# A change to a kernel

A Trainium2 kernel in raw Bass. Each change is traced through the code before it is run; then its result is given, and at the end why.

## The inputs

From the reference program:

~~~python
D_MODEL = 2048
BATCH = 1
SEQ = 256
DEPTH = 2
CHUNK = 64
N_MIXERS = 2
N_LAYERS_A = (DEPTH + 1) // 2
N_LAYERS_B = DEPTH // 2
FOX_HEADS = 16
FOX_HEAD_DIM = D_MODEL // FOX_HEADS
FOX_QKV = FOX_HEADS * FOX_HEAD_DIM
FOX_IN = 3 * FOX_QKV + FOX_HEADS
FOX_Q_BLOCK = 128
FOX_FORGET_BIAS = 3.0
SWA_Q_HEADS = 32
SWA_KV_HEADS = 4
SWA_HEAD_DIM = D_MODEL // SWA_Q_HEADS
SWA_Q = SWA_Q_HEADS * SWA_HEAD_DIM
SWA_KV = SWA_KV_HEADS * SWA_HEAD_DIM
SWA_IN = SWA_Q + 2 * SWA_KV
SWA_WINDOW = 128
SWA_WIN_CHUNKS = SWA_WINDOW // CHUNK
ROPE_THETA = 10000.0
D_FF = 11 * D_MODEL // 4
CONV_WIDTH = 3
EPS = 1e-6
kernel_name = "fox_swa_sink_convglu_hybrid"
_drawn_inputs = setup_inputs
def setup_inputs(seed: int = 0) -> dict:
    key = jax.random.key(seed)
    ks = jax.random.split(key, 17)
    def normal(k, shape, scale):
        return jax.random.normal(k, shape, jnp.float32) * scale
    out_scale = (2 * DEPTH) ** -0.5
    return {
        "x": normal(ks[0], (BATCH, SEQ, D_MODEL), 1.0),
        "attn_norm": 1.0 + normal(ks[1], (DEPTH, D_MODEL), 0.1),
        "ffn_norm": 1.0 + normal(ks[2], (DEPTH, D_MODEL), 0.1),
        "fox_w_in": normal(ks[3], (N_LAYERS_A, D_MODEL, FOX_IN), D_MODEL ** -0.5),
        "fox_f_bias": FOX_FORGET_BIAS + normal(ks[4], (N_LAYERS_A, FOX_HEADS), 0.5),
        "fox_q_norm": 1.0 + normal(ks[5], (N_LAYERS_A, FOX_HEAD_DIM), 0.1),
        "fox_k_norm": 1.0 + normal(ks[6], (N_LAYERS_A, FOX_HEAD_DIM), 0.1),
        "fox_w_out": normal(ks[7], (N_LAYERS_A, FOX_QKV, D_MODEL), FOX_QKV ** -0.5 * out_scale),
        "swa_w_in": normal(ks[8], (N_LAYERS_B, D_MODEL, SWA_IN), D_MODEL ** -0.5),
        "swa_q_norm": 1.0 + normal(ks[9], (N_LAYERS_B, SWA_HEAD_DIM), 0.1),
        "swa_k_norm": 1.0 + normal(ks[10], (N_LAYERS_B, SWA_HEAD_DIM), 0.1),
        "swa_sinks": normal(ks[11], (N_LAYERS_B, SWA_Q_HEADS), 0.5),
        "swa_w_out": normal(ks[12], (N_LAYERS_B, SWA_Q, D_MODEL), SWA_Q ** -0.5 * out_scale),
        "ffn_w_up": normal(ks[13], (DEPTH, D_MODEL, 2 * D_FF), D_MODEL ** -0.5),
        "ffn_conv_w": normal(ks[14], (DEPTH, CONV_WIDTH, D_FF), CONV_WIDTH ** -0.5),
        "ffn_conv_b": normal(ks[15], (DEPTH, D_FF), 0.02),
        "ffn_w_down": normal(ks[16], (DEPTH, D_FF, D_MODEL), D_FF ** -0.5 * out_scale),
    }
def setup_inputs(seed=0):
    import zlib
    import numpy as np
    out = dict(_drawn_inputs(seed))
    spreads = {}
    factors = {'fox_q_norm': 3.259,
     'fox_k_norm': 3.726,
     'swa_q_norm': 7.133,
     'swa_k_norm': 7.045,
     'swa_sinks': 8.0,
     'ffn_conv_b': 6.973}
    for name, (base, spread) in spreads.items():
        noise = np.random.default_rng([zlib.crc32(name.encode()), seed]).standard_normal(out[name].shape)
        drawn = base * np.exp(spread * noise) if base else spread * noise
        out[name] = __import__('jax').numpy.asarray(drawn.astype(out[name].dtype))
    for name, factor in factors.items():
        out[name] = (out[name] * factor).astype(out[name].dtype)
    return out
~~~

## The kernel

This version passes the check below. Parts that the changes do not touch are left out, as marked.

~~~python
from contextlib import ExitStack
import numpy as np
import concourse.bass as bass
from concourse import mybir
F32 = mybir.dt.float32
F32R = mybir.dt.float32r
ACT = mybir.ActivationFunctionType
ALU = mybir.AluOpType
AX_X = mybir.AxisListType.X
P = 128
D = 2048
T = 256
TT = T // P
KT = D // P
FF = 11 * D // 4
FT = FF // P
LAYERS = 2
# ... lines 18 to 20 left out
SWA_H, SWA_KV, SWA_D = 32, 4, 64
# ... lines 22 to 26 left out
RAW = 4
UNIT = 1024
GROUP4 = 8
DOWN_UNITS = FT // 2
UP_GROUPS = FF // 512
OUT_UNITS = KT * D // UNIT
U_FOX = 0
F_AT = 8
U_FOX_OUT = U_FOX + 24 * FOX_GROUPS + 2
U_FFN = [U_FOX_OUT + OUT_UNITS, 0]
U_SWA = U_FFN[0] + 2 * GROUP4 * UP_GROUPS + 4 * DOWN_UNITS
SWA_CHUNKS = 5
# ... lines 39 to 75 stand in the diff
    parts["ident"] = np.eye(P)
    parts["causal"] = np.where(i[:, None] >= i[None, :], 0.0, NEG)
    half = SWA_D // 2
    j = np.arange(SWA_D)
    inv = np.float32(10000.0) ** (-np.arange(half, dtype=np.float32) / np.float32(half))
    ang = np.arange(T, dtype=np.float32)[:, None] * inv.astype(np.float32)[j % half][None, :]
# ... lines 82 to 84 left out
    at, cols = {}, 0
    for name, a in parts.items():
        at[name] = (cols, cols + a.shape[1])
        cols += a.shape[1]
    return np.concatenate([a.astype(np.float32) for a in parts.values()], axis=1), at
def trunk(nc, x, attn_norm, ffn_norm, fox_w_in, fox_f_bias, fox_q_norm, fox_k_norm, fox_w_out,
          swa_w_in, swa_q_norm, swa_k_norm, swa_sinks, swa_w_out, ffn_w_up, ffn_conv_w,
# ... lines 92 to 97 stand in the diff
            return ctx.enter_context(nc.semaphore(name))
        place = [nc.sbuf_base + (-nc.sbuf_base) % 512]
        def sb(name, shape, dt=F32, at=None):
            size = int(np.prod(shape[1:])) * 4
            size += -size % 32
            if at is None:
                at = place[0]
                place[0] += size
# ... lines 106 to 112 stand in the diff
        gains = sb("gains", [P, 2 * LAYERS, KT])
        conv = sb("conv", [P, LAYERS, 4, FT])
        eps = sb("eps", [P, 1])
        rln = sb("rln", [P, T])
        rbc = sb("rbc", [P, T])
        rcol = sb("rcol", [P, TT])
# ... lines 119 to 141 stand in the diff
        inr = [region]
        place[0] = region + FT * 2 * T * 4
        def rg(name, shape, dt=F32):
            size = int(np.prod(shape[1:])) * 4
            size += -size % 32
            inr[0] += size
            assert inr[0] <= region + FT * 2 * T * 4
# ... lines 149 to 194 left out
        lss = rg("lss", [P, 4, 4])
        rls = rg("rls", [P, 4, 4])
        nsk = rg("nsk", [P, SWA_GROUPS, 2])
# ... lines 198 to 203 stand in the diff
        w_land = [sem(f"w_land{s}") for s in range(RAW)]
        x_land = [sem(f"x_land{q}") for q in range(4)]
        i_land = sem("i_land")
# ... lines 207 to 210 left out
        hi_ready = sem("hi_ready")
        lo_ready = sem("lo_ready")
        unit_done = sem("unit_done")
# ... lines 214 to 220 left out
        a_ss = sem("a_ss")
# ... lines 222 to 286 left out
        v_gate = sem("v_gate")
        v_gr = sem("v_gr")
        v_yr = sem("v_yr")
        v_tap = sem("v_tap")
        a_silu = sem("a_silu")
        a_u = sem("a_u")
        v_up = sem("v_up")
        v_gu = sem("v_gu")
        a_gh = sem("a_gh")
# ... lines 296 to 305 stand in the diff
        a_ev = sem("a_ev")
        v_e = sem("v_e")
        def rows(w, k0, kk, c0, cc):
            return w[k0 * P:(k0 + kk) * P, c0:c0 + cc].rearrange("(k p) c -> p k c", p=P)
# ... lines 310 to 314 left out
        FOX_ORDER = [(g, j) for g in range(4) for j in range(8)]
        SWA_ORDER = [(g, j) for js in ((0, 1, 2, 3, 4), (5,), (6, 7)) for g in (0, 1) for j in js] + FOX_ORDER[16:]
# ... lines 317 to 320 left out
        def fox_plan():
            steps = []
            for p in range(FOX_GROUPS + 1):
# ... lines 324 to 341 left out
                first = {0: [("xt", 0, 1), ("prep", 0, 3), ("ss", 0, 2)], 1: [("xt", 0, 2), ("ss", 0, 3)], 3: [("xt", 0, 3)],
# ... lines 343 to 357 left out
        def swa_plan():
            steps = []
            for slot in range(8 * SWA_CHUNKS + SWA_OUT_EARLY):
                before, after = [], []
                for m in range(SWA_GROUPS):
                    c, i = m // 2 + 1, m % 2
                    at = slot - (8 * c + (13 if c in (2, 3) else 12) + (4 if c < SWA_CHUNKS - 1 else 2) * i)
# ... lines 365 to 368 left out
                c, at = divmod(slot - 7, 8)
# ... lines 370 to 387 left out
        def border_steps(units, n, last):
            steps, waiting = [], None
            for u, kind, g, j in units:
# ... lines 391 to 393 left out
                if n <= 3 and waiting is not None:
                    steps += [("xt", n, waiting), ("prep", n, waiting)]
                    waiting = None
                if n <= 3 and j == last:
                    steps.append(("ss", n, g))
                    waiting = g
            return steps
        def out_plan(base, first, n):
            order = FOX_ORDER if n == 1 else SWA_ORDER
# ... lines 403 to 435 stand in the diff
            return 6 if n % 2 and n > 1 else 7
        def pt_bank(n):
            return 6 + n % 2
# ... lines 439 to 465 left out
        def _(sp):
            def load(u, src, slot):
                n = src.shape[1]
                if not isinstance(u, int) or u >= RAW:
                    sp.wait_ge(lo_ready, u - RAW + 1)
                sp.dma_start(raw[slot][:, :].rearrange("p (k c) -> p k c", k=n), src)\
                    .then_inc(w_land[slot], 16)
# ... lines 473 to 475 left out
            for q, units in enumerate(((0, 1), (2, 3), (4,), (5,))):
                for t in range(TT):
                    c = slice(512 * q, 512 * q + 512)
                    sp.dma_start(xk[:, t, c], x[0, t * P:(t + 1) * P, c]).then_inc(x_land[q], 16)
# ... lines 480 to 482 left out
            sp.dma_start(grow[:, 2:4, :], ffn_norm.rearrange("l (k p) -> k l p", p=P)).then_inc(c_land, 16)
            for l in range(LAYERS):
                sp.dma_start(small[:, 4 * l:4 * l + 3, :], ffn_conv_w[l].rearrange("j (f p) -> f j p", p=P)).then_inc(c_land, 16)
                sp.dma_start(small[:, 4 * l + 3, :], ffn_conv_b[l].rearrange("(f p) -> f p", p=P)).then_inc(c_land, 16)
            for p in range(FOX_GROUPS):
                for j in range(24):
                    if p == 0 and j < 6:
                        continue
                    if p == 0 and j == F_AT:
                        for i in range(2):
                            load(U_FOX + F_AT + i, rows(fox_in, 8 * i, 8, F0, P), (U_FOX + F_AT + i) % RAW)
                        for dst, src in ((mask[:, 0:P], cs("causal")),
                                         (qg0[:, :], fox_q_norm[0].rearrange("(p a) -> p a", a=1)),
                                         (kg[:, :], fox_k_norm[0].rearrange("(p a) -> p a", a=1))):
                            sp.dma_start(dst, src).then_inc(f_land, 16)
                        sp.wait_ge(v_set, 4)
                        sp.dma_start(fb[112:128, :], fox_f_bias[0].rearrange("(p a) -> p a", a=1)).then_inc(f_land, 16)
                    if p == 1 and j == 0:
                        sp.dma_start(gq[:, :], swa_q_norm[0].partition_broadcast(P)).then_inc(s_land, 16)
                        sp.dma_start(gk[:, :], swa_k_norm[0].partition_broadcast(P)).then_inc(s_land, 16)
                        sp.dma_start(sinks[:, :], swa_sinks[0].partition_broadcast(P)).then_inc(s_land, 16)
                    fox_load(p, j)
            for n in range(OUT_UNITS):
# ... lines 506 to 520 stand in the diff
            for n in range(8 * SWA_CHUNKS):
                c0 = 512 * (n // 8 - 1) if n >= 8 else D
                load(U_SWA + n, rows(swa_in, 2 * (n % 8), 2, c0, 512), (U_SWA + n) % RAW)
            for n, (g, j) in enumerate(SWA_ORDER):
                load(U_SWA_OUT + n, rows(swa_w_out[0], 2 * j, 2, 512 * g, 512), (U_SWA_OUT + n) % RAW)
            ffn_loads(1)
            for q in range(4):
                if q < 3:
                    sp.wait_ge(v_x, x_after(4, q))
                for t in range(TT):
                    if q == 3:
                        sp.wait_ge(v_out, t + 1)
                    c = slice(512 * q, 512 * q + 512)
                    sp.dma_start(out[0, t * P:(t + 1) * P, c], xk[:, t, c]).then_inc(o_land, 16)
            sp.wait_ge(o_land, 8 * 16)
        @block.scalar
        def _(act):
            cs = lambda name: consts[:, col[name][0]:col[name][1]]
# ... lines 539 to 541 left out
            def conv_hi(u, slot):
                act.wait_ge(w_land[slot], 16 * (u // RAW + 1))
                if u >= RAW:
# ... lines 545 to 552 stand in the diff
                    return
                act.activation(whi[slot][:, :], raw[slot][:, :], ACT.Copy).then_inc(hi_ready, 1)
            def conv_hi_loop(layer, first, step, i, j):
                u0 = first + j
                act.wait_ge(w_land[u0 % RAW], (step // RAW * 16) * i + 16 * (u0 // RAW + 1))
                act.wait_ge(up_hi, step * i + (step * UP_GROUPS * layer + j + 1))
                act.activation(whi[u0 % RAW][:, :], raw[u0 % RAW][:, :], ACT.Copy).then_inc(hi_ready, 1)
            def square_x(n, g):
                c = slice(512 * g, 512 * g + 512)
                if n:
                    act.wait_ge(v_x, x_after(n, g))
                else:
                    act.wait_ge(x_land[g], TT * 16)
                if 4 * n + g:
# ... lines 567 to 572 stand in the diff
            def prep(n, g, part=range(4)):
                for q in part:
                    k = 4 * g + q
                    if q % 2 == 0:
                        act.wait_ge(p_xt, 8 * n + k // 2 + 1)
                    act.activation(hs[:, k, 0, :], ps[:, xt_banks(n, g) + q // 2, T * (q % 2):T * (q % 2) + T], ACT.Copy,
# ... lines 579 to 585 left out
            def step(s):
                kind, n = s[0], s[1]
                if kind == "unit":
                    if n + RAW < U_END:
                        conv_hi(n + RAW, (n + RAW) % RAW)
                elif kind == "ss":
                    square_x(n, s[2])
                elif kind == "prep":
                    prep(n, s[2])
                elif kind == "stats":
                    stats(n)
# ... lines 597 to 608 stand in the diff
                    act.wait_ge(a_rlc, n // 2 + 1)
                    act.activation(rcol[:, :], rlc[:, :], ACT.Exp, scale=-0.5).then_inc(a_rc, 1)
                elif kind == "f1":
                    act.wait_ge(unit_done, U_FOX + F_AT + 2)
                    act.wait_ge(f_land, 4 * 16)
                    act.activation(fe[96:128, :], ps[0:32, 6, 0:T], ACT.Copy)
                    act.activation(fz[96:128, :], ps[96:128, 6, 0:T], ACT.Copy).then_inc(a_fz, 1)
# ... lines 616 to 629 left out
                elif kind == "sq":
                    m = n
                    b = group_bank("QK"[m % 2], m // 2)
                    act.wait_ge(unit_done, fox_unit(24 * (m // 2) + 8 * (m % 2) + 7) + 1)
                    act.wait_ge(a_rc, 1)
                    act.wait_ge(a_ss, 4)
# ... lines 636 to 718 left out
                elif kind == "PT":
# ... lines 720 to 722 left out
                    act.activation(pT[:, n % 4, :], ps[:, pt_bank(n), 0:3 * P], ACT.Copy).then_inc(a_pt, 1)
                elif kind == "oh":
                    act.wait_ge(p_pv, n + 1)
                    act.activation(oT[:, n, 0, :], ps[:, head_bank(n), 0:T], ACT.Copy).then_inc(a_oh, 1)
# ... lines 727 to 739 left out
                elif kind == "PT2":
# ... lines 741 to 743 left out
                    act.activation(pTs[:, n % 2, :, :], ps[:, 6, :].rearrange("p (e r) -> p e r", e=4),
                                   ACT.Copy).then_inc(s_ptc, 1)
                elif kind == "oh2":
                    act.wait_ge(s_pv, n + 1)
                    act.activation(out_half(n, 0), out_acc(n), ACT.Copy).then_inc(s_oh, 1)
            def ffn(layer):
                base, it0 = U_FFN[layer], UP_GROUPS * layer
                def up_group(i, first):
                    for j in range(16):
                        conv_hi_loop(layer, base + RAW, 16, i, j)
                        if first and j == 0:
                            prep(2 * layer + 1, 3)
# ... lines 756 to 761 stand in the diff
                            act.activation(gbuf[:, :, 2:T + 2], ps[:, 0:4, 0:T], ACT.Copy).then_inc(a_g, 1)
                        if j == 11:
                            act.wait_ge(v_tap, 3 * i + (3 * it0 + 4))
                            act.activation(ybuf[:, :, :], ybuf[:, :, :], ACT.Silu).then_inc(a_silu, 1)
# ... lines 766 to 771 stand in the diff
                up_group(0, True)
                with act.Fori(1, UP_GROUPS) as i:
                    up_group(i, False)
# ... lines 775 to 795 left out
        def _(pool):
            pool.wait_ge(unit_done, U_SWA)
            pool.memset(prs[:, :, 0:2, CHUNK:P], 0.0).then_inc(g_zero, 1)
        @block.vector
        def _(dve):
            tt = dve.tensor_tensor
            def conv_lo(u):
                slot = u % RAW
                dve.wait_ge(hi_ready, u + 1)
                if U_FOX + F_AT <= u < U_FOX + F_AT + 2:
                    cols = lambda buf, c: buf[slot][:, :].rearrange("p (k c) -> p k c", c=P)[:, :, c:c + FOX_H]
                    tt(cols(whi, FOX_H), cols(raw, P - FOX_H), cols(whi, P - FOX_H).bitcast(F32), ALU.subtract).then_inc(lo_ready, 1)
                    return
                kind, m = seven_kind(u)
# ... lines 810 to 835 stand in the diff
                c1, c2 = (slice(512 * g, 512 * g + 512) for g in (2 * c, 2 * c + 1))
                if part == 0:
                    dve.wait_ge(unit_done, u + 1)
                    dve.wait_ge(a_ev, e0 // 7 + 1)
                    tt(tsum[:, 0, :], tsum[:, 0, :], q(4), ALU.subtract).then_inc(v_e, 1)
                    tt(xk[:, 0, c1], xk[:, 0, c1], q(4), ALU.add).then_inc(v_e, 1)
                    dve.wait_ge(v_e, e0 + 1)
                    tt(tsum[:, 1, :], tsum[:, 0, :], q(5), ALU.add).then_inc(v_e, 1)
                    tt(xk[:, 1, c1], xk[:, 1, c1], q(7), ALU.add).then_inc(v_e, 1)
                else:
                    dve.wait_ge(v_e, e0 + 3)
                    tt(xk[:, :, c2], xk[:, :, c2], tsum[:, 1:2, :].to_broadcast([P, TT, 512]), ALU.add).then_inc(v_e, 1)
                    dve.wait_ge(v_e, e0 + 4)
                    tt(xk[:, 1, c1], xk[:, 1, c1], tsum[:, 0, :], ALU.subtract).then_inc(v_e, 1)
                    dve.wait_ge(v_e, e0 + 5)
                    tt(xk[:, 1, c2], xk[:, 1, c2], q(7), ALU.subtract).then_inc(v_e, 1)
            def conv_lo_loop(first, step_, i, j):
                u0 = first + j
                slot = u0 % RAW
                dve.wait_ge(hi_ready, step_ * i + (u0 + 1))
                dve.wait_ge(unit_done, step_ * i + (u0 - RAW + 1))
                tt(wlo[slot][:, :], raw[slot][:, :], whi[slot][:, :].bitcast(F32), ALU.subtract).then_inc(lo_ready, 1)
            def residual(n, g, u):
                b = group_bank(("o", "d", "s", "d")[n - 1], g)
                c = slice(512 * g, 512 * g + 512)
                if n % 2 == 0:
                    dve.wait_ge(v_e, 7 * (2 * (n // 2 - 1) + g // 2 + 1))
                if n == 4 and g == 3:
                    for t in range(TT):
                        dve.wait_ge(p_half if t == 0 else unit_done, 1 if t == 0 else u + 1)
                        tt(xk[:, t, c], xk[:, t, c], ps[:, b + t, :], ALU.add).then_inc(v_out, 1)
                else:
                    dve.wait_ge(unit_done, u + 1)
                    tt(xk[:, :, c], xk[:, :, c], ps[:, b:b + 2, :], ALU.add).then_inc(v_x, 1)
            def prep(n, g, part=range(4)):
                for q in part:
                    k = 4 * g + q
                    if q % 2 == 0:
                        dve.wait_ge(a_hh, KT * n + k + 2)
                    dve.scalar_tensor_tensor(hs[:, k, 1, :], ps[:, xt_banks(n, g) + q // 2, T * (q % 2):T * (q % 2) + T],
                                             gains[:, GAIN[n], k:k + 1], hs[:, k, 0, :].bitcast(F32),
                                             ALU.mult, ALU.subtract).then_inc(v_hl, 1)
            def step(s):
                kind, n = s[0], s[1]
                if kind == "unit":
                    if n + RAW < U_END:
                        conv_lo(n + RAW)
                elif kind == "res":
# ... lines 884 to 908 stand in the diff
                    dve.wait_ge(p_tab, 2)
                    dve.tensor_copy(gains[:, 2:4, :], ps[:, 6, 8 * FT:8 * FT + 2 * KT].rearrange("p (n k) -> p n k", k=KT))
                    dve.tensor_copy(conv[:, :, :, :], ps[:, 6, 0:8 * FT].rearrange("p (l w f) -> p l w f", l=LAYERS, w=4)).then_inc(v_tab, 1)
                elif kind == "sum":
                    dve.wait_ge(a_ss, 4 * n + 4)
                    dve.reduce_sum(ssum[:, :], ssp[:, :, :], AX_X).then_inc(v_ss, 1)
                elif kind == "f1":
                    r = slice(96, 128)
                    dve.wait_ge(a_fz, 1)
                    tt(fz[r, :], fz[r, :], ps[r, 6, T:2 * T], ALU.add).then_inc(v_f, 1)
                    dve.wait_ge(v_f, 1)
                    tt(fz[r, :], fz[r, :], fe[r, :], ALU.add).then_inc(v_f, 1)
# ... lines 921 to 925 left out
                    dve.tensor_scalar(fz[r, :], fz[r, :], fb[r, 0:1], None, ALU.add).then_inc(v_f, 1)
# ... lines 927 to 969 left out
                elif kind == "rot":
                    half = SWA_D // 2
# ... lines 972 to 1001 left out
                elif kind == "wr1":
                    h, half, i = swa_tile(n), SWA_D // 2, 2 if n else 0
# ... lines 1004 to 1036 left out
                elif kind == "oh":
                    dve.wait_ge(a_oh, n + 1)
                    tt(oT[:, n, 1, :], ps[:, head_bank(n), 0:T], oT[:, n, 0, :].bitcast(F32), ALU.subtract).then_inc(v_ol, 1)
                elif kind == "S2":
# ... lines 1041 to 1052 left out
                    tt(four(sds), four(nms), skip, ALU.subtract).then_inc(s_sd, 1)
                elif kind == "pn2":
                    r = n % 4
                    dve.wait_ge(s_ex, n + 1)
                    tt(lss[:, r, :], lss[:, r, :], ess[:, r, :], ALU.add).then_inc(s_l, 1)
# ... lines 1058 to 1060 left out
                    tt(prs[:, r, :, :], prs[:, r, :, :], rls[:, r, :, None].to_broadcast([P, 4, P]), ALU.mult).then_inc(s_pn, 1)
                elif kind == "oh2":
                    dve.wait_ge(s_oh, n + 1)
                    tt(out_half(n, 1), out_acc(n), out_half(n, 0).bitcast(F32), ALU.subtract).then_inc(s_ol, 1)
            def ffn(layer):
                base, it0 = U_FFN[layer], UP_GROUPS * layer
                rms4 = rbc[:, None, :].to_broadcast([P, 4, T])
                def up_group(i, first):
                    for j in range(16):
                        conv_lo_loop(base + RAW, 16, i, j)
                        if first and j == 0:
# ... lines 1072 to 1077 stand in the diff
                            dve.wait_ge(v_gate, i + (it0 + 2))
                            dve.wait_ge(a_r, stats_no(2 * layer + 1))
                            tt(gbuf[:, :, 2:T + 2], gbuf[:, :, 2:T + 2], rms4, ALU.mult).then_inc(v_gr, 1)
                            dve.wait_ge(v_gr, i + (it0 + 1))
                            taps = conv[:, layer, :, :].rearrange("p w (i f) -> p w i f", f=4)
                        if 7 <= j < 10:
                            w = j - 7
                            if w:
                                dve.wait_ge(v_tap, 3 * i + (3 * it0 + w + 1))
# ... lines 1087 to 1093 left out
                            last.then_inc(v_tap, 1)
                        if j == 13:
                            dve.wait_ge(a_silu, i + (it0 + 1))
                            tt(ybuf[:, :, :], ybuf[:, :, :], rms4, ALU.mult).then_inc(v_yr, 1)
                        if j == 15:
                            dve.wait_ge(a_u, i + (it0 + 1))
                            tt(hf[:, :, :], hf[:, :, :], ps[:, 4:8, T:2 * T], ALU.add).then_inc(v_up, 1)
                            dve.wait_ge(v_up, i + (it0 + 2))
                            dve.wait_ge(v_yr, i + (it0 + 1))
                            tt(hf[:, :, :], hf[:, :, :], ybuf[:, :, :], ALU.mult).then_inc(v_gu, 1)
                            dve.wait_ge(a_gh, i + (it0 + 1))
                            tt(gs[:, i, :, 1, :], hf[:, :, :], gs[:, i, :, 0, :].bitcast(F32), ALU.subtract).then_inc(v_glo, 1)
                if layer:
                    dve.memset(gbuf[:, :, 0:2], 0.0)
                up_group(0, True)
                with dve.Fori(1, UP_GROUPS) as i:
                    up_group(i, False)
# ... lines 1111 to 1118 stand in the diff
            dve.wait_ge(v_set, 4)
            dve.wait_ge(p_tab, 1)
            dve.tensor_copy(gains[:, 0:2, :], ps[:, 2, 0:2 * KT].rearrange("p (n k) -> p n k", k=KT)).then_inc(v_tab, 1)
            prep(0, 0, (0, 1))
            conv_lo(0)
            prep(0, 0, (2, 3))
# ... lines 1125 to 1136 left out
        def _(pe):
            def mm_hi(slot, kj, f, width, moving, bank, first, last=False):
                c = (kj * width + f) * P
                return pe.matmul(ps[:, bank, :], whi[slot][:, c:c + P], moving.rearrange("p h t -> p (h t)"),
                                 start=first, stop=last)
            def mm_lo(slot, kj, f, width, moving, bank, last):
                c = (kj * width + f) * P
                return pe.matmul(ps[:, bank, 0:T], wlo[slot][:, c:c + P], moving[:, 0, :], start=False, stop=last)
            def mm_x(slot, w, kj, src, h, t, bank, first, last):
                return pe.matmul(ps[:, bank + t, :], src[:, h, t * P:(t + 1) * P], w[slot][:, 512 * kj:512 * kj + 512],
                                 start=first, stop=last)
# ... lines 1148 to 1159 stand in the diff
                    return pe.matmul(ps[:, bank, :], x(0), lo, start=False, stop=stop)
                pe.wait_ge(hi_ready, u + 1)
# ... lines 1162 to 1189 stand in the diff
                    free_group(s)
                for k in (2 * j, 2 * j + 1):
                    if kind == "o" and u < U_FFN[0]:
                        if g == 0:
# ... lines 1194 to 1197 left out
                    elif kind == "W" and g == 0:
                        pe.wait_ge(v_hl, 2 * KT + k + 1)
                    elif kind == "Q" and g == 0:
                        pe.wait_ge(v_hl, k + 1)
                    elif kind == "d" and g == 0:
                        pe.wait_ge(v_glo, UP_GROUPS * (0 if u < U_SWA else 1) + k // 4 + 2)
                if u == U_END - 1:
                    pe.wait_ge(lo_ready, u + 1)
                    for t in range(TT):
# ... lines 1207 to 1211 left out
                        last.then_inc(unit_done if t else p_half, 1)
                    return
                pe.wait_ge(hi_ready, u + 1)
# ... lines 1215 to 1225 left out
            def free_group(s):
                _, u, kind, g, j = s
# ... lines 1228 to 1277 left out
            def unit(s):
                _, u, kind, g, j = s
# ... lines 1280 to 1283 left out
                slot, b = u % RAW, proj_banks(u)
# ... lines 1285 to 1291 left out
            def step(s):
# ... lines 1293 to 1357 left out
                elif kind == "S2":
# ... lines 1359 to 1362 left out
                    for c in range(4):
                        k0 = key_start(c)
                        for a in range(2):
                            half = slice(SWA_D * a, SWA_D * (a + 1))
# ... lines 1367 to 1398 left out
            def ffn(layer):
                base, it0, n0 = U_FFN[layer], UP_GROUPS * layer, KT * (2 * layer + 1)
                pe.wait_ge(v_x, x_after(2 * layer + 1, 2))
                def up_group(i, first):
                    for j in range(16):
# ... lines 1404 to 1416 left out
                        order = [(kj, f) for kj in range(2) for f in range(4)]
# ... lines 1418 to 1458 left out
def kernel(**inputs):
# ... lines 1460 to 1463 left out
    for name in _INS:
        a = np.ascontiguousarray(inputs[name])
        arrays[f"in_{name}"] = a
        args.append(nc.dram_tensor(f"in_{name}", a.shape, mybir.dt.from_np(a.dtype), kind="ExternalInput").ap())
    args.append(nc.dram_tensor("out_x", (1, T, D), F32, kind="ExternalOutput").ap())
# ... lines 1469 to 1471 left out
~~~

## The check

Each version is built for the chip and then run in the instruction-level simulator with its race detector on. The run must end, and the outputs must be finite and agree with the reference within bounds. A version can fail by a data race, a semaphore race, a deadlock, NaN or inf, wrong values, a read of memory that it has not written, or a refusal by the build. The simulator fills memory that was never written with NaN and refuses most reads of bytes that still belong to an earlier tile.

## Change 1, to the kernel above

~~~diff
--- before.py
+++ after.py
@@ -39,37 +39,37 @@
 U_SWA_OUT = U_SWA + 8 * SWA_CHUNKS
 U_FFN[1] = U_SWA_OUT + OUT_UNITS
 U_END = U_FFN[1] + 2 * GROUP4 * UP_GROUPS + 4 * DOWN_UNITS
-SEVEN = 6
-SEVEN_K = [2 * s for s in range(SEVEN)]
-PLAIN_K = [k for k in range(DOWN_UNITS) if k not in SEVEN_K]
-def down_order():
-    order, left = [], [list(PLAIN_K), list(PLAIN_K)]
+SEVEN = ((9, 7), (9, 9))
+MIX_GROUPS = UP_GROUPS - 1
+RING = 6
+def down_order(layer):
+    order, seven_k = [], [2 * s for s in range(MIX_GROUPS)]
+    left = [[k for k in range(DOWN_UNITS) if k not in seven_k[:SEVEN[layer][c]]] for c in range(2)]
     def plain(c, n):
         for _ in range(n):
             k = left[c].pop(0)
             order.extend((("d", 2 * c, k), ("d", 2 * c + 1, k)))
-    def seven(c, s):
-        order.extend((("s", c, SEVEN_K[s]), ("t", c, SEVEN_K[s])))
+    def sevens(c, n):
+        for s in range(n):
+            order.extend((("s", c, seven_k[s]), ("t", c, seven_k[s])))
+            if s < n - 1:
+                plain(c, 1)
     def rest(c, n):
         ks = [left[c].pop(0) for _ in range(n)]
         order.extend([("d", 2 * c, k) for k in ks] + [("d", 2 * c + 1, k) for k in ks])
-    plain(0, 8)
-    for s in range(SEVEN):
-        seven(0, s)
-        if s < SEVEN - 1:
-            plain(0, 1)
+    plain(0, 3)
+    sevens(0, SEVEN[layer][0])
     rest(0, len(left[0]))
     rest(1, 2)
-    for s in range(SEVEN):
-        seven(1, s)
-        plain(1, 1)
+    sevens(1, SEVEN[layer][1])
     rest(1, len(left[1]))
     assert len(order) == 4 * DOWN_UNITS
     return order
-DOWN_ORDER = down_order()
-FIRST_OF = [min(i for i, s in enumerate(DOWN_ORDER) if s[:2] == ("d", g)) for g in range(4)]
-LAST_OF = [max(i for i, s in enumerate(DOWN_ORDER) if s[:2] == ("d", g)) for g in range(4)]
-LAST_SEVEN = [max(i for i, s in enumerate(DOWN_ORDER) if s[:2] == ("t", c)) for c in range(2)]
+DOWN_ORDER = [down_order(layer) for layer in range(LAYERS)]
+FIRST_OF = [[min(i for i, s in enumerate(order) if s[:2] == ("d", g)) for g in range(4)] for order in DOWN_ORDER]
+LAST_OF = [[max(i for i, s in enumerate(order) if s[:2] == ("d", g)) for g in range(4)] for order in DOWN_ORDER]
+LAST_SEVEN = [[max(i for i, s in enumerate(order) if s[:2] == ("t", c)) for c in range(2)] for order in DOWN_ORDER]
+PAIRS = [(layer, c, i) for layer, order in enumerate(DOWN_ORDER) for i, (kind, c, k) in enumerate(order) if kind == "s"]
 def constant_table():
     i = np.arange(P)
     parts = {}
@@ -92,6 +92,7 @@
           ffn_conv_b, ffn_w_down, out):
     table, col = constant_table()
     consts = nc.inline_tensor(table, name="const_table").ap()
+    mix = nc.dram_tensor("mix", (LAYERS, UP_GROUPS, P, 4 * 2 * P), F32, kind="Internal").ap()
     c_rows = nc.dram_tensor("c_rows", (FOX_H, T), F32, kind="Internal").ap()
     with ExitStack() as ctx:
         def sem(name):
@@ -106,7 +107,9 @@
             assert at + size <= nc.sbuf_usable_end, (name, at + size)
             return nc.alloc_sbuf_tensor_at(name, shape, dt, offset=at)
         xk = sb("xk", [P, TT, D])
+        raw_at = place[0]
         raw = [sb(f"raw{s}", [P, UNIT]) for s in range(RAW)]
+        raw_pair = [sb(f"raw_pair{s}", [P, 4, 512], at=raw_at + 2 * s * UNIT * 4) for s in range(RAW // 2)]
         whi = [sb(f"whi{s}", [P, UNIT], F32R) for s in range(RAW)]
         wlo = [sb(f"wlo{s}", [P, UNIT], F32R) for s in range(RAW)]
         ident = sb("ident", [P, P])
@@ -119,23 +122,21 @@
         rlc = sb("rlc", [P, TT])
         ssp = sb("ssp", [P, TT, 4])
         ssum = sb("ssum", [P, TT])
+        place[0] += -place[0] % 512
+        sqj_at = place[0]
         sqj = sb("sqj", [P, TT, 512])
-        place[0] += -place[0] % 512
-        hs_at = place[0]
         hs = sb("hs", [P, KT, 2, T], F32R)
         hf_at = place[0]
         hf = sb("hf", [P, 4, T])
         ybuf_at = place[0]
         ybuf = sb("ybuf", [P, 4, T])
         gbuf = sb("gbuf", [P, 4, T + 2])
-        xs = sb("xs", [P, SEVEN, 3, 2, P], F32R, at=hs_at)
-        tsum_at = hs_at + SEVEN * 3 * 2 * P * 4
-        tsum = sb("tsum", [P, 4, 512], at=tsum_at)
-        thi = sb("thi", [P, 4, 512], F32R, at=tsum_at + 8192)
-        tlo = sb("tlo", [P, 4, 512], F32R, at=tsum_at + 16384)
-        xf = sb("xf", [P, SEVEN, 2, T], at=tsum_at)
-        xc = sb("xc", [P, SEVEN, 4, P], at=tsum_at + SEVEN * 2 * T * 4)
-        assert tsum_at + 24576 <= place[0]
+        mix_out = sb("mix_out", [P, 4, 2, P], F32R, at=sqj_at)
+        tsum = sb("tsum", [P, 4, 512], at=sqj_at)
+        thi = sb("thi", [P, 4, 512], F32R, at=sqj_at + 8192)
+        tlo = sb("tlo", [P, 4, 512], F32R, at=sqj_at + 16384)
+        xs = [sb(f"xs{r}", [P, 4, 2, P], F32R, at=sqj_at + 24576 + r * 4096) for r in range(RING)]
+        assert sqj_at + 24576 + RING * 4096 <= place[0]
         place[0] += -place[0] % 512
         region = place[0]
         gs = sb("gs", [P, UP_GROUPS, 4, 2, T], F32R, at=region)
@@ -198,6 +199,7 @@
         gq = sb("gq", [P, SWA_D])
         gk = sb("gk", [P, SWA_D])
         sinks = sb("sinks", [P, SWA_H])
+        xc = sb("xc", [P, 4, P], at=region + (UP_GROUPS - 1) * 4 * 2 * T * 4)
         small = sb("small", [FT, 4 * LAYERS, P], at=ybuf_at)
         grow = sb("grow", [KT, 2 * LAYERS, P], at=hf_at)
         ps = ctx.enter_context(nc.psum_tensor("ps", [P, 8, 512], F32))
@@ -296,10 +298,13 @@
         v_glo = sem("v_glo")
         p_half = sem("p_half")
         v_out = sem("v_out")
-        v_xf = sem("v_xf")
+        v_x1 = sem("v_x1")
+        v_x2 = sem("v_x2")
         v_xc = sem("v_xc")
         a_xh = sem("a_xh")
         v_xs = sem("v_xs")
+        x_sent = sem("x_sent")
+        x_back = [sem(f"x_back{r}") for r in range(RING)]
         v_t = sem("v_t")
         a_th = sem("a_th")
         v_tl = sem("v_tl")
@@ -403,33 +408,35 @@
             return border_steps([(base + i, "o") + order[i] for i in range(first, OUT_UNITS)], n, 7)
         def down_plan(layer):
             base, n, steps = U_FFN[layer] + 16 * UP_GROUPS, 2 * layer + 2, []
-            for i, (kind, g, k) in enumerate(DOWN_ORDER):
+            for i, (kind, g, k) in enumerate(DOWN_ORDER[layer]):
                 u = base + i
-                steps += {1: [("xf", layer)], 4: [("xc", layer)], 7: [("xs", layer)]}.get(i, [])
                 for c in range(2):
-                    at = i - LAST_SEVEN[c]
+                    at = i - LAST_SEVEN[layer][c]
                     if at in (1, 2):
-                        steps.append(("ev", n, c, at - 1, base + LAST_SEVEN[c]))
-                if i in LAST_OF:
+                        steps.append(("ev", n, c, at - 1, base + LAST_SEVEN[layer][c]))
+                if i in LAST_OF[layer]:
                     steps.append(("res", n, g, u))
                 steps.append(("unit", u, kind, g, k))
                 if n == 2:
-                    if i in LAST_OF:
+                    at = i - LAST_SEVEN[layer][1]
+                    if at in (3, 5):
+                        steps += [("xt", n, at // 4), ("prep", n, at // 4), ("ss", n, at // 4)]
+                    if i in LAST_OF[layer][2:]:
                         steps.append(("ss", n, g))
-                    at = i - LAST_SEVEN[1]
-                    if at in (3, 5):
-                        steps += [("xt", n, at // 4), ("prep", n, at // 4)]
-                    if i == LAST_OF[2] + 1:
+                    if i == LAST_OF[layer][2] + 1:
                         steps += [("xt", n, 2), ("prep", n, 2)]
             return steps
-        def seven_no(layer, c, k):
-            return 2 * SEVEN * layer + SEVEN * c + SEVEN_K.index(k)
+        def down_unit(layer, i):
+            return U_FFN[layer] + 16 * UP_GROUPS + i
         def seven_kind(u):
-            for layer in range(LAYERS):
-                i = u - U_FFN[layer] - 16 * UP_GROUPS
-                if 0 <= i < 4 * DOWN_UNITS and DOWN_ORDER[i][0] != "d":
-                    return DOWN_ORDER[i][0], seven_no(layer, *DOWN_ORDER[i][1:])
+            for m, (layer, c, i) in enumerate(PAIRS):
+                if u - down_unit(layer, i) in (0, 1):
+                    return "st"[u - down_unit(layer, i)], m
             return None, None
+        def pairs_done(layer, c):
+            return sum(p[:2] <= (layer, c) for p in PAIRS)
+        def first_pair(m):
+            return m == 0 or PAIRS[m][0] != PAIRS[m - 1][0]
         def head_bank(h):
             return 4 + h % 2
         def qt_bank(n):
@@ -506,15 +513,31 @@
                 load(U_FOX_OUT + n, rows(fox_w_out[0], 2 * (n % 8), 2, 512 * (n // 8), 512), (U_FOX_OUT + n) % RAW)
             def ffn_loads(layer):
                 base = U_FFN[layer]
-                with sp.Fori(0, UP_GROUPS) as i:
+                def up_loads(i, first):
                     for j in range(16):
                         w = ffn_w_up[layer].rearrange("(k p) (h g c) -> p k h g c", p=P, h=2, c=512)
                         k0 = 2 * (j % 8)
                         load(base + 16 * i + j, w[:, k0:k0 + 2, j // 8, i, :], (base + j) % RAW)
-                base += 16 * UP_GROUPS
-                for i, (kind, g, k) in enumerate(DOWN_ORDER):
+                        if j == 13 and not first:
+                            sp.wait_ge(v_xs, i + (MIX_GROUPS * layer + 1))
+                            sp.dma_start(mix[layer, i, :, :], mix_out[:, :, :, :].bitcast(F32).rearrange("p a h t -> p (a h t)")).then_inc(x_sent, 16)
+                up_loads(0, True)
+                with sp.Fori(1, UP_GROUPS) as i:
+                    up_loads(i, False)
+                for i, (kind, g, k) in enumerate(DOWN_ORDER[layer]):
                     col = {"d": g, "s": 2 * g, "t": 2 * g + 1}[kind]
-                    load(base + i, rows(ffn_w_down[layer], 2 * k, 2, 512 * col, 512), (base + i) % RAW)
+                    load(down_unit(layer, i), rows(ffn_w_down[layer], 2 * k, 2, 512 * col, 512), down_unit(layer, i) % RAW)
+                    kind, m = seven_kind(down_unit(layer, i) - 2)
+                    if kind == "s":
+                        if first_pair(m):
+                            sp.wait_ge(unit_done, down_unit(layer, 0))
+                            sp.wait_ge(v_glo, UP_GROUPS * (layer + 1) + 1)
+                            sp.wait_ge(x_sent, 16 * (MIX_GROUPS * (layer + 1) + 1))
+                        if m >= RING:
+                            sp.wait_ge(unit_done, down_unit(PAIRS[m - RING][0], PAIRS[m - RING][2]) + 2)
+                        group = DOWN_ORDER[layer][PAIRS[m][2]][2] // 2
+                        sp.dma_start(xs[m % RING][:, :, :, :].bitcast(F32).rearrange("p a h t -> p (a h t)"), mix[layer, group + 1, :, :])\
+                            .then_inc(x_back[m % RING], 16)
             ffn_loads(0)
             sp.wait_ge(unit_done, U_SWA - 8)
             sp.dma_start(swa_tab[:, :, :, :].rearrange("p a t d -> p (a t d)"), consts[:, col["cos"][0]:col["sin"][1]]).then_inc(s_land, 16)
@@ -545,8 +568,8 @@
                     act.wait_ge(unit_done, u - RAW + 1)
                 kind, m = seven_kind(u)
                 if kind == "t":
-                    act.activation(whi[slot][:, 512:1024], raw[slot][:, 512:1024], ACT.Copy).then_inc(hi_ready, 1)
-                    act.wait_ge(v_t, 4 * m + 4)
+                    act.activation(whi[slot][:, 0:512], raw[slot][:, 0:512], ACT.Copy).then_inc(hi_ready, 1)
+                    act.wait_ge(v_t, 3 * m + 3)
                     if m:
                         act.wait_ge(v_tl, m)
                     act.activation(thi[:, :, :], tsum[:, :, :], ACT.Copy).then_inc(a_th, 1)
@@ -567,6 +590,8 @@
                     act.wait_ge(a_ss, 4 * n + g)
                 if n == 1:
                     act.wait_ge(f_rd, 2 * FOX_GROUPS)
+                if n == 2:
+                    act.wait_ge(v_e, 7 * 2)
                 for t in range(TT):
                     last = act.activation(sqj[:, t, :], xk[:, t, c], ACT.Square, accum_out=ssp[:, t, g:g + 1])
                 last.then_inc(a_ss, 1)
@@ -597,12 +622,8 @@
                 elif kind == "ev":
                     if s[3] == 0:
                         act.wait_ge(unit_done, s[4] + 1)
-                        act.wait_ge(v_tl, SEVEN * (2 * (n // 2 - 1) + s[2] + 1))
+                        act.wait_ge(v_tl, pairs_done(n // 2 - 1, s[2]))
                         act.activation(tsum[:, 0, :], ps[:, 6, :], ACT.Copy).then_inc(a_ev, 1)
-                elif kind == "xs":
-                    act.wait_ge(v_xc, 4 * n + 4)
-                    act.activation(xs[:, :, :, 0, :], xc[:, :, 0:3, :], ACT.Copy)
-                    act.activation(gs[:, 0:SEVEN, 0, 0, P:T], xc[:, :, 3, :], ACT.Copy).then_inc(a_xh, 1)
                 elif kind == "rcol":
                     act.wait_ge(v_ss, n + 1)
                     act.activation(rlc[:, :], ssum[:, :], ACT.Ln, bias=eps[:, 0:1], scale=1.0 / D).then_inc(a_rlc, 1)
@@ -756,6 +777,11 @@
                         if first and j == 3:
                             stats(2 * layer + 1)
                             act.preload_act_table_set("silu_and_others")
+                        if not first and j == 3:
+                            act.wait_ge(a_ss, 8 * layer + 8)
+                            act.wait_ge(v_xc, i + MIX_GROUPS * layer)
+                            act.wait_ge(x_sent, 16 * i + 16 * MIX_GROUPS * layer)
+                            act.activation(mix_out[:, :, 0, :], xc[:, :, :], ACT.Copy).then_inc(a_xh, 1)
                         if j == 7:
                             act.wait_ge(unit_done, 16 * i + (base + 8))
                             act.wait_ge(v_tap, 3 * i + (3 * it0 + 1))
@@ -766,6 +792,8 @@
                         if j == 15:
                             act.wait_ge(unit_done, 16 * i + (base + 16))
                             act.wait_ge(v_glo, i + (it0 + 1))
+                            if not first:
+                                act.wait_ge(v_xc, i + MIX_GROUPS * layer)
                             act.activation(hf[:, :, :], ps[:, 4:8, 0:T], ACT.Copy).then_inc(a_u, 1)
                             act.wait_ge(v_gu, i + (it0 + 1))
                             act.activation(gs[:, i, :, 0, :], hf[:, :, :], ACT.Copy).then_inc(a_gh, 1)
@@ -810,26 +838,29 @@
                 if kind == "s":
                     seven_sums(u, m)
                 if kind == "t":
-                    half = slice(512, 1024)
+                    half = slice(0, 512)
                     tt(wlo[slot][:, half], raw[slot][:, half], whi[slot][:, half].bitcast(F32), ALU.subtract).then_inc(lo_ready, 1)
                     dve.wait_ge(a_th, m + 1)
                     tt(tlo[:, :, :], tsum[:, :, :], thi[:, :, :].bitcast(F32), ALU.subtract).then_inc(v_tl, 1)
                     return
                 tt(wlo[slot][:, :], raw[slot][:, :], whi[slot][:, :].bitcast(F32), ALU.subtract).then_inc(lo_ready, 1)
             def seven_sums(u, m):
-                first, second = raw[u % RAW], raw[(u + 1) % RAW]
-                b11, b21 = first[:, 0:512], first[:, 512:1024]
-                b12, b22 = second[:, 0:512], second[:, 512:1024]
+                layer, c, _ = PAIRS[m]
+                both = raw_pair[u % RAW // 2]
+                b21, b22, b12 = both[:, 0, :], both[:, 2, :], both[:, 3:4, :].to_broadcast([P, 2, 512])
                 dve.wait_ge(w_land[u % RAW], 16 * (u // RAW + 1))
                 dve.wait_ge(w_land[(u + 1) % RAW], 16 * ((u + 1) // RAW + 1))
+                if first_pair(m):
+                    dve.wait_ge(unit_done, down_unit(layer, 0))
+                    dve.wait_ge(v_glo, UP_GROUPS * (layer + 1) + 1)
+                    dve.wait_ge(x_sent, 16 * (MIX_GROUPS * (layer + 1) + 1))
                 if m:
                     dve.wait_ge(v_tl, m)
-                    dve.wait_ge(v_e, 7 * (m // SEVEN))
-                tt(tsum[:, 0, :], b11, b12, ALU.add).then_inc(v_t, 1)
-                tt(tsum[:, 1, :], b12, b22, ALU.add).then_inc(v_t, 1)
-                dve.wait_ge(v_t, 4 * m + 1)
+                    dve.wait_ge(v_e, 7 * (2 * layer + c))
+                tt(tsum[:, 0:2, :], both[:, 1:3, :], b12, ALU.add).then_inc(v_t, 1)
+                dve.wait_ge(v_t, 3 * m + 1)
                 tt(tsum[:, 2, :], tsum[:, 0, :], b22, ALU.add).then_inc(v_t, 1)
-                dve.wait_ge(v_t, 4 * m + 3)
+                dve.wait_ge(v_t, 3 * m + 2)
                 tt(tsum[:, 3, :], tsum[:, 2, :], b21, ALU.add).then_inc(v_t, 1)
             def seven_out(n, c, part, u):
                 e0, q = 7 * (2 * (n // 2 - 1) + c), lambda b: ps[:, b, :]
@@ -884,25 +915,6 @@
                     residual(n, s[2], s[3])
                 elif kind == "ev":
                     seven_out(n, s[2], s[3], s[4])
-                elif kind == "xf":
-                    dve.wait_ge(unit_done, U_FFN[n] + 16 * UP_GROUPS)
-                    dve.wait_ge(v_glo, UP_GROUPS * (n + 1) + 1)
-                    part = lambda h: gs[:, 0:SEVEN, 0:2, h, :].bitcast(F32)
-                    tt(xf[:, :, :, :], part(0), part(1), ALU.add).then_inc(v_xf, 1)
-                elif kind == "xc":
-                    a11, a21, a12, a22 = (xf[:, :, f, t * P:t * P + P] for f in range(2) for t in range(TT))
-                    n1, s3, s4, s1 = (xc[:, :, i, :] for i in range(4))
-                    dve.wait_ge(v_xf, n + 1)
-                    tt(s1, a21, a22, ALU.subtract).then_inc(v_xc, 1)
-                    tt(s3, a11, a21, ALU.subtract).then_inc(v_xc, 1)
-                    dve.wait_ge(v_xc, 4 * n + 1)
-                    tt(n1, a11, s1, ALU.subtract).then_inc(v_xc, 1)
-                    dve.wait_ge(v_xc, 4 * n + 3)
-                    tt(s4, a12, n1, ALU.subtract).then_inc(v_xc, 1)
-                elif kind == "xs":
-                    dve.wait_ge(a_xh, n + 1)
-                    tt(xs[:, :, :, 1, :], xc[:, :, 0:3, :], xs[:, :, :, 0, :].bitcast(F32), ALU.subtract)
-                    tt(gs[:, 0:SEVEN, 0, 1, P:T], xc[:, :, 3, :], gs[:, 0:SEVEN, 0, 0, P:T].bitcast(F32), ALU.subtract).then_inc(v_xs, 1)
                 elif kind == "prep":
                     prep(n, s[2])
                 elif kind == "tab":
@@ -1072,6 +1084,20 @@
                             prep(2 * layer + 1, 3)
                         if first and j == 1:
                             step(("sum", 2 * layer + 1))
+                        if not first and j == 1:
+                            n1, s3, s4, s1 = (xc[:, a, :] for a in range(4))
+                            a12, a22, a11, a21 = (hf[:, f, t * P:t * P + P] for f in range(2) for t in range(TT))
+                            dve.wait_ge(v_gu, i + it0)
+                            dve.wait_ge(v_xs, i + MIX_GROUPS * layer)
+                            tt(s1, a21, a22, ALU.subtract)
+                            tt(s3, a11, a21, ALU.subtract).then_inc(v_x1, 1)
+                            dve.wait_ge(v_x1, i + MIX_GROUPS * layer)
+                            tt(n1, a11, s1, ALU.subtract).then_inc(v_x2, 1)
+                            dve.wait_ge(v_x2, i + MIX_GROUPS * layer)
+                            tt(s4, a12, n1, ALU.subtract).then_inc(v_xc, 1)
+                        if not first and j == 5:
+                            dve.wait_ge(a_xh, i + MIX_GROUPS * layer)
+                            tt(mix_out[:, :, 1, :], xc[:, :, :], mix_out[:, :, 0, :].bitcast(F32), ALU.subtract).then_inc(v_xs, 1)
                         if j == 7:
                             dve.wait_ge(a_g, i + (it0 + 1))
                             tt(gbuf[:, :, 2:T + 2], gbuf[:, :, 2:T + 2], ps[:, 0:4, T:2 * T], ALU.add).then_inc(v_gate, 1)
@@ -1111,8 +1137,9 @@
                 for s in down_plan(layer):
                     step(s)
             dve.memset(ones_t[:, :], 1.0).then_inc(v_set, 1)
-            for free in (v_gate, v_up, v_tap, v_glo):
+            for free in (v_gate, v_up, v_tap, v_glo, v_xs):
                 dve.sem_inc(free, 1)
+            dve.sem_inc(x_sent, 16)
             dve.memset(eps[:, :], EPS).then_inc(v_set, 1)
             dve.memset(gbuf[:, :, 0:2], 0.0).then_inc(v_set, 1)
             dve.memset(fb[96:128, :], 0.0).then_inc(v_set, 1)
@@ -1148,12 +1175,12 @@
             def seven_unit(s):
                 _, u, kind, c, k = s
                 layer, i = (0 if u < U_SWA else 1), k // 2
-                m, slot = seven_no(layer, c, k), u % RAW
-                first, last = k == SEVEN_K[0], k == SEVEN_K[-1]
+                m, slot = seven_kind(u)[1], u % RAW
+                first, last = i == 0, i == SEVEN[layer][c] - 1
                 w = lambda buf, kj: buf[slot][:, 512 * kj:512 * kj + 512]
                 sums = lambda buf, a: buf[:, a, :]
                 act_in = lambda f, t: (lambda h: gs[:, i, f, h, t * P:t * P + P])
-                mixed = lambda a: (lambda h: xs[:, i, a, h, :])
+                mixed = lambda a: (lambda h: xs[m % RING][:, a, h, :])
                 def product(bank, x, hi, lo, start, stop):
                     pe.matmul(ps[:, bank, :], x(0), hi, start=start, stop=False)
                     pe.matmul(ps[:, bank, :], x(1), hi, start=False, stop=False)
@@ -1162,28 +1189,29 @@
                 pe.wait_ge(lo_ready, u + 1)
                 if kind == "s":
                     if first:
-                        pe.wait_ge(v_xs, layer + 1)
                         pe.wait_ge(v_up, UP_GROUPS * (layer + 1) + 1)
                         if c:
                             pe.wait_ge(v_e, 7 * (2 * layer + c))
-                    product(4, act_in(0, 0), w(whi, 0), w(wlo, 0), first, last)
-                    product(0, act_in(1, 0), w(whi, 1), w(wlo, 1), False, False).then_inc(unit_done, 1)
+                    product(4, act_in(1, 0), w(whi, 1), w(wlo, 1), first, last)
+                    product(0, act_in(0, 0), w(whi, 0), w(wlo, 0), False, False).then_inc(unit_done, 1)
                     return
-                product(2, mixed(2), w(whi, 1), w(wlo, 1), False, False)
+                pe.wait_ge(x_back[m % RING], 16 * (m // RING + 1))
+                product(2, mixed(2), w(whi, 0), w(wlo, 0), False, False)
                 pe.wait_ge(a_th, m + 1)
                 pe.wait_ge(v_tl, m + 1)
-                product(5, act_in(0, 1), sums(thi, 0), sums(tlo, 0), first, last)
+                product(5, mixed(3), sums(thi, 0), sums(tlo, 0), first, last)
                 product(7, mixed(1), sums(thi, 1), sums(tlo, 1), first, last)
                 product(6, mixed(0), sums(thi, 2), sums(tlo, 2), first, last)
-                product(1, act_in(1, 1), sums(thi, 3), sums(tlo, 3), False, False).then_inc(unit_done, 1)
+                product(1, act_in(0, 1), sums(thi, 3), sums(tlo, 3), False, False).then_inc(unit_done, 1)
             def token_unit(s):
                 _, u, kind, g, j = s
                 if kind in "st":
                     seven_unit(s)
                     return
-                at = u - U_FFN[0 if u < U_SWA else 1] - 16 * UP_GROUPS
-                opens = at == FIRST_OF[g] if kind == "d" else j == 0
-                closes = at == LAST_OF[g] if kind == "d" else j == KT // 2 - 1
+                layer = 0 if u < U_SWA else 1
+                at = u - down_unit(layer, 0)
+                opens = at == FIRST_OF[layer][g] if kind == "d" else j == 0
+                closes = at == LAST_OF[layer][g] if kind == "d" else j == KT // 2 - 1
                 slot, b = u % RAW, group_bank("s" if kind == "o" and u >= U_SWA else kind, g)
                 src = lambda k: {"o": oT, "d": gs}.get(kind, hs)[:, k, :, :] if kind != "d" else gs[:, k // 4, k % 4, :, :]
                 if opens:
~~~

### Trace

1. Hunks in order.
- `SEVEN` becomes per layer and column pair, `((9, 7), (9, 9))`; `MIX_GROUPS` = 10, `RING` = 6; new `down_order(layer)`, `PAIRS` (34 pairs).
- New DRAM tensor `mix` [2, 11, 128, 1024].
- `raw_pair[0..1]` alias `raw[0..1]` and `raw[2..3]`.
- `mix_out`, `tsum` at `sqj_at`; `thi` +8192, `tlo` +16384; six `xs` slots from +24576.
- `xc` placed over `gs[:, 10]`.
- New semaphores `v_x1`, `v_x2`, `x_sent`, `x_back[6]`; `v_xf` goes.
- `down_plan`: xf/xc/xs steps go; `ss` for groups 0, 1 moves later; new helpers.
- SP: store `mix_out` to `mix`, reload into `xs`.
- ACT `conv_hi` "t": half 0:512, `v_t` counts by 3.
- `square_x` waits `v_e` 14 at n = 2.
- ACT "ev" uses `pairs_done`; "xs" goes.
- ACT up group: copy `xc` to `mix_out`; extra `v_xc` wait.
- DVE `conv_lo`, `seven_sums` on `raw_pair`.
- DVE xf/xc/xs steps go.
- DVE up group: builds `xc`, low half of `mix_out`.
- Presets: `v_xs` 1, `x_sent` 16.
- PE `seven_unit` operands; `token_unit` per-layer indices.

2. Order and parity. Layer 0, c = 0: plain k = {1,3,…,17,18,19,20,21}, 13 entries. `plain(0, 3)` gives indices 0–5; nine pairs and eight plains run 6–39; `rest` of 2 gives 40–43. c = 1: `rest(1, 2)` 44–47; seven pairs, six plains 48–73; `rest` of 7 gives 74–87. Total 88. Layer 1, c = 1: 48–81, then 3 left, 82–87. Every "s" index is even. `U_FOX_OUT` = 24·G+2, `U_FFN[0]` = 24·G+34, all later offsets (176, 264, 72) are multiples of 4, so `down_unit` is even: an "s" unit sits in slot 0 or 2, and `raw_pair[u % RAW // 2]` covers s and t.

3. Layout. `sqj` is 4096 B, `hs` 32768 B, `hf` and `ybuf` 4096 B each, `gbuf` 4128 B: 49184 B. The assert needs 24576+24576 = 49152 ≤ 49184; it holds. `xs[0..2]` lie on `hs` rows k = 10–15, `xs[3]` on `hf`, `xs[4]` on `ybuf`, `xs[5]` on `gbuf` bytes 0–4095. `tsum` covers `sqj` and `hs` k = 0,1; `thi` k = 2–5; `tlo` k = 6–9. `xc` starts at 10·8192, the start of `gs[:, 10]`, 2048 B.

4. Up-phase counters, layer 0. DVE trip i waits `v_xs ≥ i`: preset 1 plus one per earlier trip gives i; trip 10 leaves 11, which layer 1 trip 1 needs. SP trip i waits `v_xs ≥ i+1`, the low-half write of trip i. ACT trip i waits `x_sent ≥ 16i`: the stores of trips 1…i−1 plus the preset; only one store is in flight at a time. Totals 176 and 336 match `16*(MIX_GROUPS*(layer+1)+1)`. `hf` overwrite at j = 15 waits `v_xc ≥ i`, which follows the `s4` read. Does `gs[:, 10]` overwrite `xc` while DVE reads it at j = 5? ACT's `gs` copy waits `v_gu`, raised by a DVE op at j = 15, after the `v_xs` op; DVE's own low write follows `a_gh`. `mix[layer, g+1]` holds group g, and the reload uses `group + 1` ≤ 9. A cycle at SP j = 13? The wait needs ACT j = 3 and DVE j = 5 of the same trip, which convert units up to j+4 = 9, already loaded. No cycle.

5. Arithmetic. With a11, a21 on f = 1 and a12, a22 on f = 0, b11 = `both[:,1]`, b21 = `both[:,0]`, b22 = `both[:,2]`, b12 = `both[:,3]`: `tsum[0]` = b11+b12, `tsum[1]` = b22+b12, then +b22, +b21. Bank 4 = a11·b11, bank 0 = a12·b21, bank 2 = s4·b22 with b22 in `whi[t][:, 0:512]`, bank 5 = s1·t0 with s1 = `mixed(3)`, bank 1 = a22·t3 with a22 = `act_in(0, 1)`. The relabelling is consistent. Row pair k = 2s maps to group s, f = 0,1.

6. Ring reload and `v_e`. The reload for pair m is issued after load i+2; `m ≥ RING` waits the t unit of pair m−6 (`+2`). SP's load i+2 needs `lo_ready` of i−2 only, so PE's `x_back` wait is met. `v_e ≥ 7*(2*layer+c)` equals the old `7*(m//SEVEN)`. `pairs_done` gives 9, 16, 25, 34.

7. Is `hs` rewritten while pairs still run? Layer 0, `LAST_SEVEN[0][1]` = 73; `prep` 0 at i = 76, `prep` 1 at 78, after `xt` on PE behind unit 73. `LAST_OF` = 41, 43, 80, 87, so `prep` 2 comes at 81. `ss` for groups 0, 1 writes `sqj` over `tsum` only after `v_e ≥ 14`; the order 0, 1, 2, 3 of `a_ss` is kept.

8. `gbuf` padding. Layer 0's last reload into `xs[5]` is m = 11; `dve.memset(gbuf[:, :, 0:2], 0.0)` in `ffn(1)` comes after DVE's `unit_done` waits past unit 87, and PE had waited `x_back[5]`. First reload over `hf`, `ybuf`, `gbuf` follows SP's wait `v_glo ≥ 12`. Ordered. The memset-to-tap order rides on later `v_gate`, `v_gr` waits.

9. `thi`/`tsum` first write. Pair 0's "s" is converted at step i = 2: DVE waits `unit_done ≥ down_unit(0)`, `v_glo`, `x_sent`; `thi` waits `v_t ≥ 3`, `tlo` waits `a_th`. For m > 0, does `thi` overwrite what PE's pair m−1 reads? `conv_hi` waits `unit_done ≥ u−3`, i.e. unit u−4 done; pairs are at least four units apart, so the previous t unit is u−4 or an earlier one. Closed by that wait.

10. Raw reuse. SP reloads the s slot after `lo_ready ≥ u+1`, raised by the DVE op after the three `tsum` ops on the same queue. The t slot's second half is read only by `tsum`, likewise earlier on DVE. Same-engine reads: `n1` reads `s1`, covered by `v_x1` on the following op; `s4` waits `v_x2`. The Trainium skill, page VectorE: DVE Perf Modes, warns that a same-engine read-after-write needs a semaphore; these have one.

11. `mix_out` against `sqj`. ACT j = 3 waits `a_ss ≥ 8·layer+8`, the last square of n = 1 or 3. The reverse: `square_x` at n = 3 comes after n = 2's `v_e` wait, and DVE had waited `x_sent ≥ 176`. Does `xc` at layer 0 trip 1 clash with attention buffers in `region`? DVE waits `v_gu ≥ 1`, behind up group 0, which follows the out projection. In layer 1 the same holds with `v_gu ≥ 12`. `sb` places `gq`, `gk`, `sinks` after the region.

12. `x_sent` preset. DVE's `sem_inc(x_sent, 16)` precedes the first store through `v_xs ≥ 2`, so ACT's wait at 16 has one source. The Trainium skill, page DMA: Bandwidth & Descriptors, asks that a DMA semaphore be dedicated and 0 at first DMA use; this one is 16 and shared with an engine increment. Whether the build enforces it is not printed. The float32r `xs` is written through an F32 view, so no cast is asked of SP.

13. PSUM. Removed `pe.wait_ge(v_xs, …)`: `gs` reads of group s ≤ 8 are covered by the `v_glo` waits of "d" units with g == 0: pair 0 after k = 1,3,5, pair s after plain k = 5+2s, group ≥ s. `free_group` lines are left out.

14. Weighing. No certain fault was found. The possible ones are a refusal or semaphore complaint over the preset `x_sent`, and an alias race in the `sqj_at` area. The riskiest new access is the reload into `xs` over `hs`, `hf`, `ybuf`, `gbuf`, closed by the `first_pair` waits on `unit_done`, `v_glo` and `x_sent`. The forecast is a pass.

Verdict before the run: it passes the check (chance of passing: 62 in 100).

### Result

The version read memory that it had not written, or went out of bounds.

~~~text
RuntimeError: Attempt to read data for sbuf tensor raw_pair0_54 (id: 11) accessed memory that's potentially conflicting with
  - raw0_50 (line 108, 
~~~

## Trying a fix

The message refuses a read through sbuf tensor `raw_pair0_54` (id 11), because its bytes conflict with `raw0_50` of line 108; the text is cut after that. `raw_pair` places second tensors over `raw`, while SP's `load` writes only through `raw[slot]`. The first reader is `seven_sums`, with `both = raw_pair[u % RAW // 2]`. Its two `w_land` waits order the data, but the bytes belong to `raw0` and `raw1`. The `raw_pair` line of the change set this off. A repair has to let the landing and the sums use one tensor and keep the two-column add. One `raw_all` allocation with `raw` and `raw_pair` as slices does so for both pairs; separate adds would lose the merged operation. The other overlays that the change places, `xs`, `tsum`, `thi`, `tlo`, `mix_out` and `xc`, are written and read under their own names.

~~~diff
--- before.py
+++ after.py
@@ -108,7 +108,7 @@
             return nc.alloc_sbuf_tensor_at(name, shape, dt, offset=at)
         xk = sb("xk", [P, TT, D])
-        raw_at = place[0]
-        raw = [sb(f"raw{s}", [P, UNIT]) for s in range(RAW)]
-        raw_pair = [sb(f"raw_pair{s}", [P, 4, 512], at=raw_at + 2 * s * UNIT * 4) for s in range(RAW // 2)]
+        raw_all = sb("raw_all", [P, RAW * UNIT])
+        raw = [raw_all[:, s * UNIT:(s + 1) * UNIT] for s in range(RAW)]
+        raw_pair = [raw_all[:, 2 * s * UNIT:2 * (s + 1) * UNIT].rearrange("p (k c) -> p k c", c=512) for s in range(RAW // 2)]
         whi = [sb(f"whi{s}", [P, UNIT], F32R) for s in range(RAW)]
         wlo = [sb(f"wlo{s}", [P, UNIT], F32R) for s in range(RAW)]
~~~

Every landing and every sum now goes through `raw_all`, so no other tensor owns the bytes. The total stays 4 * 4096 = 16384 bytes per partition, and all later offsets and semaphore counts stay. The printed users slice `raw[slot]`, which a view allows, as `cols` already slices a rearranged view. Risks are a left-out line that needs a tensor handle, and a second fault in the `sqj_at` overlays or the preset `x_sent`. A pass is more likely than not. Chance of passing: 76 in 100.

The patched version passed the check.

The run confirms that one tensor for the landing and the sums satisfies the check; it was not run on a chip. Addresses, operations and waits are as before, so the patch only quiets an ownership check. It gives up nothing: the merged add stays, and no other printed place needs mending. The pass met the risks it named, a left-out line needing a handle, the `sqj_at` overlays and the preset, without a failure.

## Why change 1 failed

The deciding rule comes from the check's statement and the message, not from a skill page: the simulator refuses most reads of bytes that still belong to another tensor, whatever waits stand before them. Before the change the sums read `raw[u % RAW]` and `raw[(u + 1) % RAW]`, the names that the loads wrote.

Only the checker objects: the `raw` slots of 4096 B are contiguous and the waits precede the read, so the landed weights would be read (not run on a chip).

The trace in hindsight. Step 1 noted "`raw_pair[0..1]` alias `raw[0..1]` and `raw[2..3]`", and step 2 closed with "`raw_pair[u % RAW // 2]` covers s and t". That settles addresses only. Steps 5 and 10 checked operands and reuse order, assuming that bytes loaded as `raw` may be read as `raw_pair`. No step asked who writes under that name; a search of the printed lines shows one declaration, one read and no write. Step 14 ranked the `xs` reload riskiest, and its forecast of a pass was wrong.

One more correction: step 13's "plain k = 5+2s" holds only up to s = 6, since pairs 7 and 8 follow k = 18 and 19; both belong to group 9, so its conclusion stands. Step 12 left open whether the build accepts the preset of `x_sent`: the patched version keeps it and passed, which settles nothing for the chip.

To carry over. When a change places a new SBUF tensor with `at=` over an existing one, find a write under the new name before its first read. If it only re-views bytes written under the old name, the simulator refuses most such reads even with correct waits.
